# Two-layer transformer forward pass with conditioned modulation and mixed attention

A Trainium2 kernel in Tile, and a series of changes to it. Each change is traced through the code, then its result is given.

`Stream` loads weight units through `nc.sync` into `raw` tiles in the order that `plan` lists, splits most of them into a high and a low F32R part up to `la` = 3 splits ahead, and hands these to TensorE, whose `mm3` sums three products in PSUM. Units marked "auto" are consumed inside `pump`, and units marked "man" by `mod_step` during the softmax loop; each calls `mod_mac`, in which VectorE multiplies the unit with `sb`, the Silu of `crow`, and sums it into the next of the 64 columns of `modc`. ScalarE and VectorE do the norms, softmax and gating, and generators run by `pipe` or from `bgq` interleave the attention tasks with weight products. Semaphores and slot waits are derived from the order in which the code accesses each tile, so a read sees the writes that stand before it in the code.

## The inputs

The reference program's inputs, by name, type and shape:

~~~text
x: float32 [1, 256, 2048]
c: float32 [1, 2048]
ctx: float32 [1, 256, 2048]
c_ctx: float32 [2048]
w_mod: float32 [1, 2048, 12288]
b_mod: float32 [1, 12288]
g_attn: float32 [1, 2048]
g_ffn: float32 [1, 2048]
w_in: float32 [1, 2048, 3136]
g_q: float32 [1, 512]
w_uq: float32 [1, 512, 1536]
g_kv: float32 [1, 512]
w_ukv: float32 [1, 512, 2048]
na_rpb: float32 [1, 4, 15, 31]
w_fnet: float32 [1, 4, 128, 128]
w_out: float32 [1, 2048, 2048]
w_up: float32 [1, 2048, 11264]
conv_w: float32 [1, 3, 11264]
conv_b: float32 [1, 11264]
w_down: float32 [1, 5632, 2048]
g_final: float32 [2048]
norm_mix_g_2: float32 [1, 2048]
w_in_2: float32 [1, 2048, 8704]
sink_logits_2: float32 [1, 16]
w_branch_a_2: float32 [1, 1024, 2048]
w_branch_b_2: float32 [1, 1024, 2048]
w_out_2: float32 [1, 2048, 2048]
norm_ffn_g_2: float32 [1, 2048]
w_ffn_in_2: float32 [1, 2048, 11264]
w_ffn_down_2: float32 [1, 5632, 2048]
norm_final_g_2: float32 [2048]
~~~

## The kernel

This version passes the check below. Parts that the changes do not touch are left out, as marked.

~~~python
import numpy as np
import concourse.bass as bass
import concourse.tile as tile
from concourse import mybir
F32 = mybir.dt.float32
F32R = mybir.dt.float32r
AF = mybir.ActivationFunctionType
ALU = mybir.AluOpType
AX = mybir.AxisListType
PSUM = bass.MemoryType.PSUM
P = 128
T = 256
D = 2048
KD = D // P
EPS = 1e-6
NA_SCALE = 128 ** -0.5
MLA_SCALE = 192 ** -0.5
NEG = -1.0e30
HPAIRS = [(0, 4), (1, 5), (2, 6), (3, 7), (8, 12), (9, 13), (10, 14), (11, 15)]
C_ID, C_ONE, C_SEL = 0, 128, 256
C_PERS = 258
C_COS, C_SIN, C_ROT = 258, 514, 770
C_NA = 898
C_DFC, C_DFL, C_DSL = 962, 1218, 1730
C_B1 = 962
C_END1 = 2242
C_D3, C_M01, C_MNEG, C_TRI, C_NEG1 = 2242, 2626, 2754, 2882, 3010
C_END = 3138
V_B = 0
V_GATTN, V_GFFN, V_GFIN, V_NMIX, V_NFFN, V_NFIN = 96, 112, 128, 144, 160, 176
V_GQ, V_GKV = 192, 196
V_CB = 200
V_CW = 288
V_END = 552
NMAN = 16
class Stream:
    def __init__(self, nc, units, rawp, hip, lop, nraw, la, auto):
        self.auto = auto
        self.nc, self.units = nc, units
        self.rawp, self.hip, self.lop = rawp, hip, lop
        self.nraw, self.la = nraw, la
        self.u_dma = 0
        self.free = [False] * len(units)
        self.raw = {}
        self.ops = []
        self.subtag = []
        for u, (tag, ap, n, cuts) in enumerate(units):
            if cuts is None:
                self.ops.append((tag, u, 0, n, True))
                continue
            for i in range(len(cuts) - 1):
                self.ops.append(("split", u, cuts[i], cuts[i + 1], i == len(cuts) - 2))
                self.subtag.append(tag)
        self.pos = self.s_split = self.s_take = 0
        self.held = 0
        self.ready = {}
    def pump_dma(self):
        while self.u_dma < len(self.units) and (
            self.u_dma < self.nraw or self.free[self.u_dma - self.nraw]
        ):
            tag, ap, n, cuts = self.units[self.u_dma]
            t = self.rawp.tile([P, 2048], F32, tag="raw", name=f"raw{self.u_dma}")
            self.nc.sync.dma_start(t[:, :n], ap)
            self.raw[self.u_dma] = t
            self.u_dma += 1
    def release(self, u):
        self.free[u] = True
        del self.raw[u]
        self.pos += 1
        self.pump_dma()
    def pump(self):
        self.pump_dma()
        while self.pos < len(self.ops):
# ... lines 74 to 77 left out
            if kind == "split":
                if self.s_split >= self.s_take + self.la:
                    break
                hi = self.hip.tile([P, 1024], F32R, tag="hi", name=f"hi{self.s_split}")
                lo = self.lop.tile([P, 1024], F32R, tag="lo", name=f"lo{self.s_split}")
# ... lines 83 to 87 left out
                if last:
                    self.release(u)
                else:
                    self.pos += 1
            elif kind == "auto":
                self.auto(raw)
                self.release(u)
            else:
                break
    def take(self, tag, n=1):
        self.s_take += self.held
        self.held = n - 1
        self.pump()
        s = self.s_take
        assert self.subtag[s] == tag, (tag, self.subtag[s])
        self.s_take += 1
        self.pump()
        if n == 1:
            return self.ready.pop(s)
        return [self.ready.pop(s + i) for i in range(n)]
    def take_raw(self, tag):
        self.pump()
        kind, u, a, b, last = self.ops[self.pos]
        assert kind == tag, (kind, tag)
        return self.raw[u]
    def done_raw(self):
        self.release(self.ops[self.pos][1])
        self.pump()
def plan(a):
    units = []
    def add(tag, ap, cuts):
        units.append((tag, ap, cuts[-1] if cuts else ap.shape[-1], cuts))
    H2 = (0, 1024, 2048)
    HQ = (0, 768, 1408)
    mods = [a["wmt"][i] for i in range(64)]
    def mod(n, tag="auto"):
        for _ in range(n):
            units.append((tag, mods.pop(0), 2048, None))
    for kt in range(KD):
        add("wma", a["wma"][kt, 0], None)
        add("wma", a["wma"][kt, 1], None)
        if kt % 2 == 0:
            add("win1", a["win1"][kt // 2], H2)
    add("kr", a["wkr"], H2)
    mod(1)
    for tag, n, m in (("f", 4, 1), ("qn", 4, 1), ("kn", 4, 4), ("vn", 4, 4)):
        for i in range(n):
            add(tag, a["w" + tag][i], H2)
            if m == 4:
                mod(2)
            elif i % 2:
                mod(1)
    for i in range(3):
        add("uq", a["wuq"][i], H2)
    for i in range(4):
        add("ukv", a["wukv"][i], H2)
        mod(1)
    mod(NMAN, "man")
    for i in range(16):
        add("out", a["wout"][i], H2)
        if i % 2 and len(mods) > 16:
            mod(1)
    def f1(p):
        add("up", a["wup"][2 * p], H2)
        add("up", a["wup"][2 * p + 1], H2)
    def d1(q):
        for ct in range(16):
            add("down", a["wdown"][q, ct], HQ)
    for i in range(12):
        f1(i)
        if mods:
            mod(min(2, len(mods)))
    assert not mods
    for q in range(4):
        d1(q)
        for i in range(11 * (q + 1) + 1, min(11 * (q + 2) + 1, 44)):
            f1(i)
    for tag, n in (("qa", 8), ("ka", 2), ("va", 2), ("qb", 8), ("kb", 8), ("vb", 8), ("ga", 16)):
        for i in range(n):
            add(tag, a["w" + tag][i], H2)
    for i in range(16):
        add("gb", a["wgb"][i], H2)
        add("ya", a["wya"][i], H2)
    for i in range(16):
        add("out2", a["wout2"][i], H2)
    def f2(p):
        add("fin", a["wfin"][2 * p], H2)
        add("fin", a["wfin"][2 * p + 1], H2)
    def d2(q):
        for ct in range(16):
            add("fdn", a["wfdn"][q, ct], HQ)
    for i in range(12):
        f2(i)
    for q in range(4):
        d2(q)
        for i in range(11 * (q + 1) + 1, min(11 * (q + 2) + 1, 44)):
            f2(i)
    return units
def emit(tc, nc, a, dump=lambda name, t: None):
    V, S, PE = nc.vector, nc.scalar, nc.tensor
    open_pools = []
    def pool(name, bufs=1, side="left", space=None):
        kw = dict(name=name, bufs=bufs, reuse_waits="tile")
        if space is not None:
            kw["space"] = space
        else:
            kw["side"] = side
        cm = tc.tile_pool(**kw)
        p = cm.__enter__()
        open_pools.append(cm)
        p_cm[id(p)] = cm
        return p
    p_cm = {}
    def close(p):
        cm = p_cm.pop(id(p))
        open_pools.remove(cm)
        cm.__exit__(None, None, None)
    def mm(out, l, r, start, stop, **kw):
        PE.matmul(out, l, r, start=start, stop=stop, **kw)
    def mm3(out, wh, wl, xh, xl, first, last, **kw):
        PE.matmul(out, wh, xh, start=first, stop=False, **kw)
        PE.matmul(out, wh, xl, start=False, stop=False, **kw)
        PE.matmul(out, wl, xh, start=False, stop=last, **kw)
# ... lines 211 to 213 left out
    wlo = pool("wlo", 4)
    ws = Stream(nc, plan(a), wraw, whi, wlo, 4, 3, lambda raw: mod_mac(raw))
    bgq = []
    def bg(n=1):
        while n > 0 and bgq:
            try:
                next(bgq[0])
                n -= 1
            except StopIteration:
                bgq.pop(0)
    def bg_all():
        while bgq:
            bg(1)
    def pipe(tasks, lag=(0, 2, 3)):
        n = len(tasks)
        for tick in range(n + lag[-1]):
            for j in range(len(lag)):
                t = tick - lag[j]
                if 0 <= t < n:
                    tasks[t][j]()
            yield
    cst = cpool.tile([P, C_PERS], F32, name="cst")
    nc.gpsimd.dma_start(cst, a["cst"][:, 0:C_PERS])
    ident = cst[:, C_ID:C_ID + 128]
    ones = cst[:, C_ONE:C_ONE + 128]
    sel = cst[:, C_SEL:C_SEL + 2]
    vec = cpool.tile([P, V_END], F32, name="vec")
    nc.gpsimd.dma_start(vec, a["vec"])
    sinks = cpool.tile([P, 16], F32, name="sinks")
    nc.gpsimd.dma_start(sinks, a["sinks"].partition_broadcast(P))
    modc = cpool.tile([P, 64], F32, name="modc")
    small = pool("small", 4)
    keep = pool("keep")
    K8 = keep.tile([P, 8, T], F32R, name="K8")
    def rsqrt_tok(acc, ntt, psp, pstag, name):
        pm = psp.tile([P, 512], F32, tag=pstag, name=f"pm_{name}")
        for t in range(ntt):
            mm(pm[:, t:t + 1], acc[:, t * P:(t + 1) * P], ones[:, 0:1], True, True)
        return pm
    def rsqrt_of(src, n, inv_dim, y):
        m = small.tile([P, 4], F32, tag="rs_m", name="rs_m")
        s = small.tile([P, 4], F32, tag="rs_s", name="rs_s")
        t = small.tile([P, 4], F32, tag="rs_t", name="rs_t")
        m, s, t = m[:, :n], s[:, :n], t[:, :n]
        V.tensor_scalar(m, src, inv_dim, EPS, op0=ALU.mult, op1=ALU.add)
        S.activation(s, m, AF.Sqrt)
        V.reciprocal(y, s)
        V.tensor_tensor(t, y, y, ALU.mult)
        V.tensor_tensor(t, t, m, ALU.mult)
        V.tensor_scalar(t, t, -0.5, 1.5, op0=ALU.mult, op1=ALU.add)
        V.tensor_tensor(y, y, t, ALU.mult)
    def bcast_tok(y, ntt, psp, pstag, name):
        pb = psp.tile([P, 512], F32, tag=pstag, name=f"pb_{name}")
        for t in range(ntt):
            dg = small.tile([P, P], F32, tag="rs_d", name="rs_d", bufs=2)
            V.tensor_scalar(dg, ident, y[:, t:t + 1], None, op0=ALU.mult)
            mm(pb[:, t * P:(t + 1) * P], ones, dg, True, True)
        return pb[:, :ntt * P]
    nmod = [0]
    def mod_mac(raw):
        i = nmod[0]
        nmod[0] += 1
        V.tensor_tensor_reduce(raw, raw, sb, 1.0, 0.0, ALU.mult, ALU.add, modc[:, i:i + 1])
    def mod_step():
        mod_mac(ws.take_raw("man"))
        ws.done_raw()
    sbp = pool("sbp", side="right")
    sb = sbp.tile([P, D], F32, name="sb")
    hp = pool("hp")
    Hh = hp.tile([P, KD, 512], F32R, name="Hh")
    Hl = hp.tile([P, KD, 512], F32R, name="Hl")
    xp = pool("xp", side="right")
    xc = xp.tile([P, KD, 512], F32, name="xc")
    s1 = pool("s1", 2, side="right")
    cvt = s1.tile([P, KD, 2], F32, name="cvt", bufs=1)
    nc.gpsimd.dma_start(cvt, a["cvt"])
    s32 = s1.tile([P, KD, 32], F32, name="s32", bufs=1)
    V.memset(s32, 0.0)
    for q in range(4):
        nc.sync.dma_start(xc[:, 4 * q:4 * q + 4], a["xc"][q])
    ws.pump_dma()
    S.activation(s32[:, :, 0:2], cvt, AF.Silu)
    nc.gpsimd.dma_start(sb, a["crow"].partition_broadcast(P))
    psG = pool("psG", space=PSUM)
    psS = pool("psS", space=PSUM)
    psA = pool("psA", space=PSUM)
    pcq = [psA.tile([P, 2, 256], F32, tag=f"cq{i}", name=f"pcq{i}") for i in range(2)]
    pckv = [psA.tile([P, 512], F32, tag=f"ck{i}", name=f"pck{i}") for i in range(4)]
    def g1a(k):
        hi, lo = ws.take("win1")
        for j in range(4):
            o = pcq[j // 2][:, j % 2]
            for n, (l, r) in enumerate(((hi, Hh), (hi, Hl), (lo, Hh))):
                mm(o, l[:, j * P:(j + 1) * P], r[:, k, 0:T], k == 0 and j % 2 == 0 and n == 0,
                   k == KD - 1 and n == 2, skip_group_check=True)
        for j in range(4):
            mm3(pckv[j], hi[:, 512 + j * P:640 + j * P], lo[:, 512 + j * P:640 + j * P], Hh[:, k], Hl[:, k],
                k == 0, k == KD - 1)
    def gemv(kt):
        gps = psG.tile([P, 256], F32, tag="g", name="gps")
        for half in range(2):
            raw = ws.take_raw("wma")
            for kk8 in range(8):
                kk = half * 8 + kk8
                c = kk % 4
                mm(gps[32 * c:32 * c + 32, :], s32[:, kk, :], raw[:, kk8 * 256:(kk8 + 1) * 256],
                   kk < 4, kk >= 12, tile_position=(0, 32 * c))
            ws.done_raw()
        gsb = s1.tile([P, 256], F32, tag="gsb", name="gsb")
        V.tensor_copy(gsb, gps)
        return gsb
    gsb0 = gemv(0)
    accx = s1.tile([P, 512], F32, name="accx", bufs=1)
    for k in range(KD):
        if k == 0:
            S.activation(accx, xc[:, 0], AF.Square)
        else:
            sq = s1.tile([P, 512], F32, tag="h", name="sq")
            S.activation(sq, xc[:, k], AF.Square)
            V.tensor_tensor(accx, accx, sq, ALU.add)
    yx = small.tile([P, 4], F32, name="yx", bufs=1)
    pm = rsqrt_tok(accx, 4, psS, "s", "x")
    rsqrt_of(pm[:, 0:4], 4, 1.0 / D, yx)
    rxb = s1.tile([P, 512], F32, name="rxb", bufs=1)
    S.copy(rxb, bcast_tok(yx, 4, psS, "s", "x"))
    b1 = s1.tile([P, 16], F32, name="b1", bufs=1)
    V.tensor_scalar(b1, vec[:, V_B + 16:V_B + 32], 1.0, None, op0=ALU.add)
    S.activation(sb, sb, AF.Silu)
    for kt in range(KD):
        gsb = gemv(kt) if kt else gsb0
        if kt:
            g1a(kt - 1)
        sps = psS.tile([P, 512], F32, tag="s", name="sps")
        mm(sps[:, 0:2], gsb[:, 0:128], sel, True, True)
        mm(sps[:, 2:4], gsb[:, 128:256], sel, True, True)
        ab = s1.tile([P, 4], F32, tag="ab", name="ab")
        V.tensor_scalar(ab[:, 0:2], sps[:, 0:2], b1[:, kt:kt + 1], vec[:, V_GATTN + kt:V_GATTN + kt + 1],
                        op0=ALU.add, op1=ALU.mult)
        V.tensor_scalar(ab[:, 2:4], sps[:, 2:4], vec[:, V_B + kt:V_B + kt + 1], None, op0=ALU.add)
        t = s1.tile([P, 512], F32, tag="h", name="xr")
        V.tensor_tensor(t, xc[:, kt], rxb, ALU.mult)
        for j in range(2):
            V.tensor_scalar(t[:, j * T:(j + 1) * T], t[:, j * T:(j + 1) * T], ab[:, j:j + 1], ab[:, 2 + j:3 + j],
                            op0=ALU.mult, op1=ALU.add)
        S.copy(Hh[:, kt], t)
        V.tensor_tensor(Hl[:, kt], t, Hh[:, kt].bitcast(F32), ALU.subtract)
    g1a(KD - 1)
    dump("Hh", Hh.bitcast(F32))
    close(s1)
    close(xp)
    s2a = pool("s2a", side="right")
    kr = s2a.tile([P, 512], F32, name="kr")
    qn = s2a.tile([P, 4, T], F32, name="qn")
    kn = s2a.tile([P, 4, 512], F32, name="kn")
    vn = s2a.tile([P, 4, 512], F32, name="vn")
    rqb = s2a.tile([P, T], F32, name="rqb")
    rkb = s2a.tile([P, 512], F32, name="rkb")
    rkt = s2a.tile([P, 8], F32, name="rkt")
    s2f = pool("s2f", side="right")
    fT = s2f.tile([P, 4, T], F32, name="fT")
    rope = s2f.tile([P, 640], F32, name="rope")
    nc.gpsimd.dma_start(rope, a["cst"][:, C_COS:C_COS + 640])
    cosb, sinb, rotm = rope[:, 0:256], rope[:, 256:512], rope[:, 512:640]
    s2b = pool("s2b", side="right")
    cqh, cql = K8[:, 0:4], K8[:, 4:8]
    ckh = s2b.tile([P, 4, 512], F32R, name="ckh")
    ckl = s2b.tile([P, 4, 512], F32R, name="ckl")
    s2w = pool("s2w", 1, side="right")
    accq = s2w.tile([P, T], F32, name="accq")
    acck = s2w.tile([P, 512], F32, name="acck")
    for k in range(4):
        for src, h, l, acc, v0, n in ((pcq[k // 2][:, k % 2], cqh, cql, accq, V_GQ, T), (pckv[k], ckh, ckl, acck, V_GKV, 512)):
# ... lines 386 to 390 left out
            else:
                sq = s2w.tile([P, 512], F32, tag="sq", name="sq2", bufs=2)
# ... lines 393 to 400 left out
    def latent_norms():
        pm = pss.tile([P, 512], F32, tag="s", name="pmq")
        for t in range(2):
            mm(pm[:, t:t + 1], accq[:, t * P:(t + 1) * P], ones[:, 0:1], True, True)
        for t in range(4):
            mm(pm[:, 2 + t:3 + t], acck[:, t * P:(t + 1) * P], ones[:, 0:1], True, True)
        rsqrt_of(pm[:, 0:4], 4, 1.0 / 512, rkt[:, 0:4])
        rsqrt_of(pm[:, 4:6], 2, 1.0 / 512, rkt[:, 4:6])
        yield
        S.copy(rqb, bcast_tok(rkt[:, 0:2], 2, pss, "s", "q"))
        S.copy(rkb, bcast_tok(rkt[:, 2:6], 4, pss, "s", "k"))
        yield
    bgq.append(latent_norms())
    def unit_T(ps, tag, xh, xl, nk=16, cuts=(8, 16), n1=T):
        k = 0
        for c in cuts:
            hi, lo = ws.take(tag)
            base = k
            while k < c:
                j = k - base
                h, l = (xh[k], xl[k]) if isinstance(xh, list) else (xh[:, k, 0:n1], xl[:, k, 0:n1])
                mm3(ps, hi[:, j * P:(j + 1) * P], lo[:, j * P:(j + 1) * P], h, l, k == 0, k == nk - 1)
                k += 1
    def gbank(name):
        return psg.tile([P, 512], F32, tag="g", name=name)
# ... lines 426 to 447 left out
    pv = [pss.tile([P, 512], F32, tag="s", name=f"pv{t}") for t in range(3)]
    pv.append(pso.tile([P, 512], F32, tag="o", name="pv3"))
    for i in range(4):
        for c in range(2):
            hi, lo = ws.take("vn")
            for kk in range(2):
                k = 4 * i + 2 * c + kk
                for t in range(4):
                    for n, (l, r) in enumerate(((Hh, hi), (Hh, lo), (Hl, hi))):
                        mm(pv[t], l[:, k, t * P:(t + 1) * P], r[:, kk * 512:(kk + 1) * 512], k == 0 and n == 0,
                           k == 15 and n == 2)
    for t in range(4):
        if t % 2:
            S.copy(vn[:, t], pv[t])
        else:
            V.tensor_copy(vn[:, t], pv[t])
    bg_all()
# ... lines 465 to 473 left out
    qno = s3o.tile([P, 8, T], F32, name="qno")
    qro = s3o.tile([P, 4, T], F32, name="qro")
    kno = s3o.tile([P, 8, 512], F32, name="kno")
    kro = s3o.tile([P, 512], F32, name="kro")
    vm = s3o.tile([P, 4, 1024], F32, name="vm")
    def split_out(ps_ap, h, l, eng_hi=None):
        S.copy(h, ps_ap)
        V.tensor_tensor(l, ps_ap, h.bitcast(F32), ALU.subtract)
    fp = pool("fp", 2)
    dft = fp.tile([P, 1280], F32, name="dft", bufs=1)
    nc.gpsimd.dma_start(dft, a["cst"][:, C_DFC:C_DFC + 1280])
    wfn = fp.tile([P, 4, P], F32, name="wfn", bufs=1)
    nc.gpsimd.dma_start(wfn, a["wfn"])
    dfc = dft[:, 0:256]
    dfl = dft[:, 256:768].rearrange("p (t n) -> p t n", t=2)
    dsl = dft[:, 768:1280].rearrange("p (t n) -> p t n", t=2)
    def rotate(src, dst, psp, tag):
        pr = psp.tile([P, 512], F32, tag=tag, name="pr")
        mm(pr[:, 0:T], rotm, src, True, True)
        t1 = fp.tile([P, T], F32, tag="rt", name="rt")
        V.tensor_tensor(t1, pr[:, 0:T], sinb, ALU.mult)
        V.tensor_tensor(dst, src, cosb, ALU.mult)
        V.tensor_tensor(dst, dst, t1, ALU.add)
    def fourier(g):
        st = {}
        def a0():
            pa = pss.tile([P, 2, 256], F32, tag="s", name="pfa")
            for t in range(2):
                mm(pa[:, t], fT[:, g, t * P:(t + 1) * P], dfc, True, True)
            sA = fp.tile([P, 2, 256], F32, tag="fa", name="fa")
            S.copy(sA, pa)
            st["a"] = sA
        def a1():
            sA = st["a"]
            pb = pss.tile([P, 512], F32, tag="s", name="pfb")
            for t in range(2):
                mm(pb[:, 0:T], sA[:, t, 0:128], dfl[:, t], t == 0, False)
                mm(pb[:, 0:T], sA[:, t, 128:256], dsl[:, t], False, t == 1)
            sB = fp.tile([P, T], F32, tag="fb", name="fb")
            V.tensor_copy(sB, pb[:, 0:T])
            st["b"] = sB
        def a2():
            pc = pso.tile([P, 512], F32, tag="o", name="pfc")
            mm(pc[:, 0:T], wfn[:, g], st["b"], True, True)
            split_out(pc[:, 0:T], K8[:, g], K8[:, 4 + g])
        return [a0, a1, a2]
    def krope():
        rotate(kr[:, 0:T], kro[:, 0:T], pso, "o")
        S.copy(kro[:, T:512], kr[:, T:512])
        yield
    bgq.append(krope())
    def bc2(x, n=2):
        return x.unsqueeze(1).to_broadcast([P, n, x.shape[-1]])
    def gate2(ps):
        return ps.rearrange("p (a t) -> p a t", a=2)
    for u in range(3):
        ws_u = ws.take("uq", 2)
        pu = [gbank("ps_uq") for _ in range(2)]
        for j in range(4):
            for k in range(4):
                hi, lo = ws_u[k // 2]
                o = (k % 2) * 512 + j * P
                mm3(pu[j // 2][:, (j % 2) * T:(j % 2 + 1) * T], hi[:, o:o + P], lo[:, o:o + P], cqh[:, k], cql[:, k],
                    k == 0, k == 3)
            if j % 2:
                if u < 2:
                    c0 = 4 * u + j - 1
                    V.tensor_tensor(qno[:, c0:c0 + 2], gate2(pu[j // 2]), bc2(rqb), ALU.mult)
                else:
                    V.tensor_tensor(qro[:, j - 1:j + 1], gate2(pu[j // 2]), bc2(rqb), ALU.mult)
        bg(2)
    def qrope():
        for j in range(4):
            src = fp.tile([P, T], F32, tag="rsrc", name="rsrc")
            S.copy(src, qro[:, j])
            rotate(src, qro[:, j], pso, "o")
            yield
    bgq.append(qrope())
    bgq.append(pipe([fourier(g) for g in range(4)]))
    for u in range(2):
        ws_u = ws.take("ukv", 2)
        for j in range(4):
            ps = gbank("ps_uk")
            for k in range(4):
                hi, lo = ws_u[k // 2]
                o = (k % 2) * 512 + j * P
                mm3(ps, hi[:, o:o + P], lo[:, o:o + P], ckh[:, k], ckl[:, k], k == 0, k == 3)
            V.tensor_tensor(kno[:, 4 * u + j], ps, rkb, ALU.mult)
            bg()
    for u in range(2):
        ws_u = ws.take("ukv", 2)
        for t in range(4):
            ps = gbank("ps_uv")
            for k in range(4):
                hi, lo = ws_u[k // 2]
                o = (k % 2) * 512
                mm3(ps, ckh[:, k, t * P:(t + 1) * P], ckl[:, k, t * P:(t + 1) * P], hi[:, o:o + 512], lo[:, o:o + 512],
                    k == 0, k == 3)
            S.activation(vm[:, t, u * 512:(u + 1) * 512], ps, AF.Copy, scale=rkt[:, 2 + t:3 + t])
            bg()
    bg_all()
    dump("qno", qno)
    dump("qro", qro)
    dump("kno", kno)
    dump("kro", kro)
    dump("vm", vm)
    close(fp)
    close(s2b)
    close(s2f)
    op = pool("op", side="right")
    oh = op.tile([P, 12, T], F32R, name="oh")
    ol = op.tile([P, 12, T], F32R, name="ol")
    S.preload_act_table_set("natural_log_exp_and_others")
    s4 = pool("s4", 3)
    bm = s4.tile([P, 2, 4, 256], F32, name="bm", bufs=1)
    nc.gpsimd.dma_start(bm, a["nab"])
    mna = s4.tile([P, 64], F32, name="mna", bufs=1)
    nc.gpsimd.dma_start(mna, a["cst"][:, C_NA:C_NA + 64])
    for q in range(2):
        V.tensor_tensor(bm[:, q].rearrange("p h (r c) -> p (h r) c", c=64),
                        bm[:, q].rearrange("p h (r c) -> p (h r) c", c=64),
                        mna.unsqueeze(1).to_broadcast([P, 16, 64]), ALU.add)
    def softmax_task(score, bias, scale, vsrc, h, ocol, qb, st):
        def f0():
            ps = pss.tile([P, 512], F32, tag="s", name="ps_s")
            score(ps)
            if bias is not None:
                V.tensor_tensor(ps[:, 0:256], ps[:, 0:256], bias, ALU.add)
            mx = small.tile([P, 1], F32, tag="mx", name="mx")
            V.reduce_max(mx, ps, axis=AX.X)
            nm = small.tile([P, 1], F32, tag="nm", name="nm")
            V.tensor_scalar(nm, mx, -scale, None, op0=ALU.mult)
            pr = s4.tile([P, 512], F32, tag="p", name="p")
            sm = small.tile([P, 1], F32, tag="sm", name="sm")
            S.activation(pr, ps, AF.Exp, bias=nm, scale=scale, accum_out=sm)
            rs = small.tile([P, 1], F32, tag="rsm", name="rsm")
            V.reciprocal(rs, sm)
            S.mul(pr, pr, rs)
            st["p", qb] = pr
        def f1():
            pt = psg.tile([P, 4, P], F32, tag="g", name="ps_t")
            for k in range(4):
                PE.transpose(pt[:, k], st["p", qb][:, k * P:(k + 1) * P], ident)
            if qb == 0:
                st["pt"] = s4.tile([P, 4, T], F32, tag="pt", name="pt", bufs=2)
            S.copy(st["pt"][:, :, qb * P:(qb + 1) * P], pt)
        def f2():
            if qb == 0:
                return
            o = pso.tile([P, 512], F32, tag="o", name="ps_o")
            for k in range(4):
                mm(o[:, 0:T], vsrc[:, k, h * P:(h + 1) * P], st["pt"][:, k], k == 0, k == 3)
            split_out(o[:, 0:T], oh[:, ocol], ol[:, ocol])
        return [f0, f1, f2]
    n_man = nmod[0]
    tasks = []
    for h in range(4):
        st = {}
        for qb in range(2):
            def score(ps, h=h, qb=qb):
                mm(ps, qn[:, h, qb * P:(qb + 1) * P], kn[:, h], True, True)
            tasks.append(softmax_task(score, bm[:, qb, h], 1.0, vn, h, 8 + h, qb, st))
    for h in range(8):
        st = {}
        for qb in range(2):
            def score(ps, h=h, qb=qb):
                o = 64 * (h % 2)
                mm(ps, qno[:, h, qb * P:(qb + 1) * P], kno[:, h], True, False)
                mm(ps, qro[o:o + 64, h // 2, qb * P:(qb + 1) * P], kro[o:o + 64], False, True)
            tasks.append(softmax_task(score, None, MLA_SCALE, vm, h, h, qb, st))
    for n, _ in enumerate(pipe(tasks)):
        if n % 3 != 0 and nmod[0] < n_man + NMAN:
            mod_step()
    while nmod[0] < n_man + NMAN:
        mod_step()
    dump("oh", oh.bitcast(F32))
    close(s4)
    close(s3o)
    xres = pool("xres")
    X = xres.tile([P, KD, T], F32, name="X")
    for q in range(4):
        nc.gpsimd.dma_start(X[:, 4 * q:4 * q + 4], a["xc"][q][:, :, 0:T])
    acc1 = xres.tile([P, T], F32, name="acc1")
    acc2 = xres.tile([P, T], F32, name="acc2")
    rb = xres.tile([P, T], F32, name="rb")
    rtok = xres.tile([P, 8], F32, name="rtok")
    gt1 = xres.tile([P, 16], F32, name="gt1")
# ... lines 661 to 664 left out
    def accum_sq(acc, src, first, wp, scale=None):
        if first:
            S.activation(acc, src, AF.Square, **({} if scale is None else {"scale": scale}))
        else:
            sq = wp.tile([P, T], F32, tag="sq", name="sq5")
            S.activation(sq, src, AF.Square, **({} if scale is None else {"scale": scale}))
            V.tensor_tensor(acc, acc, sq, ALU.add)
    for ct in range(16):
        if ct % 2 == 0:
            ps = psg.tile([P, 512], F32, tag="g", name="ps_out")
        unit_T(ps[:, (ct % 2) * T:(ct % 2 + 1) * T], "out", o16[0], o16[1])
        for c in (ct - 1, ct) if ct % 2 else ():
            V.scalar_tensor_tensor(X[:, c], ps[:, (c % 2) * T:(c % 2 + 1) * T], gt1[:, c:c + 1], X[:, c],
                                   op0=ALU.mult, op1=ALU.add)
            accum_sq(acc1, X[:, c], c == 0, w5)
    dump("X1", X)
    A2 = xres.tile([P, 16], F32, name="A2")
    B2 = xres.tile([P, 16], F32, name="B2")
    gt2 = xres.tile([P, 16], F32, name="gt2")
# ... lines 684 to 689 left out
    def norm_tok(acc, y):
        pm = rsqrt_tok(acc, 2, pss, "s", "n")
        rsqrt_of(pm[:, 0:2], 2, 1.0 / D, y)
# ... lines 693 to 695 left out
    Hh = hp2.tile([P, KD, T], F32R, name="Hh2")
    Hl = hp2.tile([P, KD, T], F32R, name="Hl2")
    ap_ = pool("actp", 2, side="right")
    w6 = pool("w6", 2, side="right")
    for k in range(KD):
        t = w6.tile([P, T], F32, tag="ht", name="ht")
# ... lines 702 to 705 left out
    def act_tiles(q):
        if q not in acts:
            ah = ap_.tile([P, 11, T], F32R, tag="ah", name=f"ah{q}")
            al = ap_.tile([P, 11, T], F32R, tag="al", name=f"al{q}")
            acts[q] = (ah, al)
        return acts[q]
    def ffn1_pair(p):
        q, j = divmod(p, 11)
        ah, al = act_tiles(q)
        ps = psg.tile([P, 2, T], F32, tag="g", name="ps_up")
        u = w6.tile([P, 2, T], F32, tag="u", name="u")
# ... lines 717 to 724 left out
        sg = w6.tile([P, T], F32, tag="sg", name="sg")
        S.activation(sg, u[:, 0], AF.Silu)
        t = w6.tile([P, T], F32, tag="ht", name="at")
        V.tensor_tensor(t, sg, u[:, 1], ALU.mult)
        S.copy(ah[:, j], t)
        V.tensor_tensor(al[:, j], t, ah[:, j].bitcast(F32), ALU.subtract)
    def down1(q, last_fn):
        ah, al = act_tiles(q)
        for ct in range(16):
            if ct % 2 == 0:
                ps = psg.tile([P, 2, T], F32, tag="g", name="ps_dn")
            unit_T(ps[:, ct % 2], "down", ah, al, nk=11, cuts=(6, 11))
            for c in (ct - 1, ct) if ct % 2 else ():
                V.scalar_tensor_tensor(X[:, c], ps[:, c % 2], gt2[:, c:c + 1], X[:, c], op0=ALU.mult, op1=ALU.add)
                if last_fn:
                    last_fn(c)
    gg = xres.tile([P, 16], F32, name="gg")
    V.tensor_tensor(gg, vec[:, V_GFIN:V_GFIN + 16], vec[:, V_NMIX:V_NMIX + 16], ALU.mult)
    def finish1(ct):
        accum_sq(acc1, X[:, ct], ct == 0, w6)
        accum_sq(acc2, X[:, ct], ct == 0, w6, scale=vec[:, V_GFIN + ct:V_GFIN + ct + 1])
        g = gg[:, ct:ct + 1]
        S.activation(Hh[:, ct], X[:, ct], AF.Identity, scale=g)
        V.scalar_tensor_tensor(Hl[:, ct], X[:, ct], g, Hh[:, ct].bitcast(F32), op0=ALU.mult, op1=ALU.subtract)
# ... lines 749 to 751 left out
    for q in range(4):
        down1(q, finish1 if q == 3 else None)
        for p in range(11 * (q + 1) + 1, min(11 * (q + 2) + 1, 44)):
            ffn1_pair(p)
    dump("X2", X)
# ... lines 757 to 773 left out
    qb_ = bq.tile([P, 8, T], F32, name="qb")
    kb_ = bq.tile([P, 8, T], F32, name="kb")
    vb_ = bq.tile([P, 2, 1024], F32, name="vb")
    oap = pool("oap", side="right")
    oah = K8
    oal = oap.tile([P, 8, T], F32R, name="oal")
    c8 = pool("c8")
    cb = sb[:, 0:C_END - C_D3]
    nc.gpsimd.dma_start(cb, a["cst"][:, C_D3:C_END])
    d3 = cb[:, 0:384]
    m01 = cb[:, 384:512]
# ... lines 785 to 787 left out
    gap = c8.tile([P, 16, T], F32, name="ga")
    w8 = pool("w8", 2)
    aq = pool("aq")
    qa_ = aq.tile([P, 8, T], F32, name="qa")
    ka_ = sb[:, 1024:1536].rearrange("p (c t) -> p c t", t=T)
    va_ = sb[:, 1536:2048].rearrange("p (c t) -> p c t", t=T)
    def resid2():
        for ct in range(16):
            V.scalar_tensor_tensor(X[:, ct], X[:, ct], vec[:, V_GFIN + ct:V_GFIN + ct + 1], r1b, op0=ALU.mult, op1=ALU.mult)
            if ct % 4 == 3:
                yield
    def proj_T(tag, n, dst, scale=None):
        for i in range(n):
            if i % 2 == 0:
                ps = psg.tile([P, 512], F32, tag="g", name="ps_" + tag)
# ... lines 803 to 805 left out
            if i % 2:
                if scale is None:
                    V.tensor_tensor(dst[:, i - 1:i + 1], gate2(ps), bc2(rb), ALU.mult)
                else:
                    V.scalar_tensor_tensor(dst[:, i - 1:i + 1], gate2(ps), scale, bc2(rb), op0=ALU.mult, op1=ALU.mult)
            bg(1)
    def proj_N(tag, ncol, nu, dst, c0):
        nk = 16 // nu
        if ncol == 512:
            pn = [psg.tile([P, 512], F32, tag="g", name="ps_" + tag) for t in range(2)]
        else:
            one = psg.tile([P, 512], F32, tag="g", name="ps_" + tag)
            pn = [one[:, 0:256], one[:, 256:512]]
        for i in range(nu):
            for c in range(2):
                hi, lo = ws.take(tag)
                for kk in range(nk // 2):
                    k = nk * i + (nk // 2) * c + kk
                    for t in range(2):
                        for n, (l, r) in enumerate(((Hh, hi), (Hh, lo), (Hl, hi))):
                            st = k == 0 and n == 0 and (ncol == 512 or t == 0)
                            mm(pn[t], l[:, k, t * P:(t + 1) * P], r[:, kk * ncol:(kk + 1) * ncol], st,
                               k == 15 and n == 2, skip_group_check=True)
            bg(1)
        for t in range(2):
            S.activation(dst[:, t, c0:c0 + ncol], pn[t], AF.Copy, scale=rtok[:, 2 + t:3 + t])
    def win_task(j, half, st):
# ... lines 833 to 837 left out
        def f0():
            ps = pss.tile([P, 512], F32, tag="s", name="ps_w")
# ... lines 840 to 842 left out
            s = w8.tile([P, 384], F32, tag="e0", name="sw")
            V.scalar_tensor_tensor(s, d3, slope, ps[:, 0:384], op0=ALU.mult, op1=ALU.add)
            m = small.tile([P, 2], F32, tag="wm", name="wm")
# ... lines 846 to 848 left out
            sm = small.tile([P, 2], F32, tag="wsm", name="wsm")
            S.activation(s[:, 0:128], s[:, 0:128], AF.Exp, bias=m[:, 0:1], accum_out=sm[:, 0:1])
            S.activation(s[:, 128:384], s[:, 128:384], AF.Exp, bias=m[:, 1:2], accum_out=sm[:, 1:2])
            es = small.tile([P, 2], F32, tag="wes", name="wes")
# ... lines 853 to 858 left out
        def f1():
            pt = pss.tile([P, 512], F32, tag="s", name="ps_wt")
            for b in range(3):
                PE.transpose(pt[:, b * P:(b + 1) * P], st["s", half][:, b * P:(b + 1) * P], ident)
            t = w8.tile([P, 384], F32, tag="e1", name="pw")
            S.copy(t, pt[:, 0:384])
            st["t", half] = t
        def f2():
            if half == 0:
                st["o"] = pso.tile([P, 512], F32, tag="o", name="ps_wo")
            t = st["t", half]
            po = st["o"][o:o + 64]
            v = [va_[:, b, kv * 64:kv * 64 + 64] for b in range(2)]
            mm(po[:, 0:128], v[0], t[:, 0:128], True, True, tile_position=(0, o))
            mm(po[:, 128:256], v[0], t[:, 128:256], True, False, tile_position=(0, o))
            mm(po[:, 128:256], v[1], t[:, 256:384], False, True, tile_position=(0, o))
            if half:
                split_out(st["o"][:, 0:T], oah[:, j], oal[:, j])
        return [f0, f1, f2]
    def diag(x):
        return x.rearrange("p (b t) -> p b t", t=128)[:, 0:3:2]
    def stick_task(j, half, st):
        h = 2 * j + half
        o = 64 * half
        def f0():
            z = pss.tile([P, 512], F32, tag="s", name="ps_z")
# ... lines 885 to 887 left out
            e = w8.tile([P, 384], F32, tag="e0", name="ez")
# ... lines 889 to 894 left out
        def f1():
            z, e = st["z", half], st["e", half]
            mm(z[:, 0:256], tri, e[:, 0:256], False, True, skip_group_check=True)
            mm(z[:, 256:384], tri, e[:, 256:384], False, True, skip_group_check=True)
            mm(z[:, 128:256], neg1, e[:, 256:384], False, True, skip_group_check=True)
            zd = diag(z[:, 0:384])
            V.tensor_tensor(zd, zd, bc2(mneg), ALU.add)
            t = w8.tile([P, 384], F32, tag="e1", name="at8")
            S.activation(t, z[:, 0:384], AF.Exp)
            st["t", half] = t
        def f2():
            if half == 0:
                st["o"] = pso.tile([P, 512], F32, tag="o", name="ps_so")
            t = st["t", half]
            po = st["o"][o:o + 64]
            mm(po[:, 0:256], vb_[:, 0, h * 64:h * 64 + 64], t[:, 0:256], True, False, tile_position=(0, o))
            mm(po[:, 128:256], vb_[:, 1, h * 64:h * 64 + 64], t[:, 256:384], False, True, tile_position=(0, o))
            if half:
                split_out(st["o"][:, 0:T], obh[:, j], obl[:, j])
        return [f0, f1, f2]
    def pair_tasks(fn):
        ts = []
        for j in range(8):
            st = {}
            ts += [fn(j, 0, st), fn(j, 1, st)]
        return ts
# ... lines 921 to 924 left out
    dump("va", va_)
    bgq.append(pipe(pair_tasks(win_task)))
    proj_T("qb", 8, qb_, 0.125)
    proj_T("kb", 8, kb_)
# ... lines 929 to 934 left out
    obh = obp.tile([P, 8, T], F32R, name="obh")
    obl = obp.tile([P, 8, T], F32R, name="obl")
    bgq.append(pipe(pair_tasks(stick_task)))
    bgq.append(resid2())
    for i in range(16):
        if i % 2 == 0:
            ps = psg.tile([P, 512], F32, tag="g", name="ps_ga")
        unit_T(ps[:, (i % 2) * T:(i % 2 + 1) * T], "ga", Hh, Hl)
        if i % 2:
            V.tensor_tensor(gap[:, i - 1:i + 1], gate2(ps), bc2(rb), ALU.mult)
        bg(2 if i % 3 == 0 else 1)
    bg_all()
    dump("obh", obh.bitcast(F32))
# ... lines 948 to 950 left out
    for i in range(16):
        pg = psg.tile([P, 512], F32, tag="g", name="ps_gb")
        unit_T(pg[:, 0:T], "gb", Hh, Hl)
        sgb = w8.tile([P, T], F32, tag="e0", name="sgb")
        V.tensor_tensor(sgb, pg[:, 0:T], rb, ALU.mult)
        S.activation(sgb, sgb, AF.Sigmoid)
        py = psg.tile([P, 2, T], F32, tag="g", name="ps_y")
        for b, (xh, xl) in enumerate(((oah, oal), (obh, obl))):
            hi, lo = ws.take("ya")
            for k in range(8):
                mm3(py[:, b], hi[:, k * P:(k + 1) * P], lo[:, k * P:(k + 1) * P], xh[:, k], xl[:, k], k == 0, k == 7)
        t = w8.tile([P, T], F32, tag="e1", name="mg")
# ... lines 963 to 975 left out
    H3h = hp3.tile([P, KD, T], F32R, name="H3h")
    H3l = hp3.tile([P, KD, T], F32R, name="H3l")
    w9 = pool("w9", 2)
    for ct in range(16):
        if ct % 2 == 0:
            ps = psg.tile([P, 2, T], F32, tag="g", name="ps_out2")
        unit_T(ps[:, ct % 2], "out2", Hh, Hl)
        if ct % 2:
            V.tensor_tensor(X[:, ct - 1:ct + 1], ps, X[:, ct - 1:ct + 1], ALU.add)
        for c in (ct - 1, ct) if ct % 2 else ():
            accum_sq(acc1, X[:, c], c == 0, w9)
            g = vec[:, V_NFFN + c:V_NFFN + c + 1]
# ... lines 988 to 995 left out
    def ffn2_pair(p):
        q, j = divmod(p, 11)
        ah, al = act_tiles(q)
        ps = psg.tile([P, 2, T], F32, tag="g", name="ps_fin")
# ... lines 1000 to 1004 left out
        u = w6.tile([P, 2, T], F32, tag="u", name="u2")
        V.tensor_tensor(u, ps, bc2(rb), ALU.mult)
        sg = w6.tile([P, T], F32, tag="sg", name="sg2")
        S.activation(sg, u[:, 0], AF.Silu)
        t = w6.tile([P, T], F32, tag="ht", name="at2")
        V.tensor_tensor(t, sg, u[:, 1], ALU.mult)
        S.copy(ah[:, j], t)
        V.tensor_tensor(al[:, j], t, ah[:, j].bitcast(F32), ALU.subtract)
    def down2(q):
        ah, al = act_tiles(q)
        for ct in range(16):
            if ct % 2 == 0:
                ps = psg.tile([P, 2, T], F32, tag="g", name="ps_dn2")
            unit_T(ps[:, ct % 2], "fdn", ah, al, nk=11, cuts=(6, 11))
            if ct % 2:
                V.tensor_tensor(X[:, ct - 1:ct + 1], ps, X[:, ct - 1:ct + 1], ALU.add)
                if q == 3:
                    accum_sq(acc1, X[:, ct - 1], ct == 1, w6)
                    accum_sq(acc1, X[:, ct], False, w6)
    for p in range(12):
        ffn2_pair(p)
    for q in range(4):
        down2(q)
        for p in range(11 * (q + 1) + 1, min(11 * (q + 2) + 1, 44)):
            ffn2_pair(p)
    dump("X4", X)
    norm_tok(acc1, rtok[:, 4:6])
    S.copy(rb, bcast_tok(rtok[:, 4:6], 2, pso, "o", "n4"))
    for ct in range(16):
        V.scalar_tensor_tensor(X[:, ct], X[:, ct], vec[:, V_NFIN + ct:V_NFIN + ct + 1], rb, op0=ALU.mult, op1=ALU.mult)
        if ct % 4 == 3:
            nc.sync.dma_start(a["out"][:, ct - 3:ct + 1], X[:, ct - 3:ct + 1])
    for p in (w6, ap_, hp3):
        close(p)
    while open_pools:
        open_pools.pop().__exit__(None, None, None)
def constants():
# ... lines 1042 to 1065 left out
    c[:, C_NA:C_NA + 64] = np.tile(np.where(ok, 0.0, NEG), (2, 1))
# ... lines 1067 to 1083 left out
def layout(x, c, ctx, c_ctx, w_mod, b_mod, g_attn, g_ffn, w_in, g_q, w_uq, g_kv, w_ukv, na_rpb, w_fnet,
           w_out, w_up, conv_w, conv_b, w_down, g_final, norm_mix_g_2, w_in_2, sink_logits_2,
           w_branch_a_2, w_branch_b_2, w_out_2, norm_ffn_g_2, w_ffn_in_2, w_ffn_down_2, norm_final_g_2):
    A = np.ascontiguousarray
    def cols(w):
        k, n = w.shape
        return A(w.reshape(k // P, P, n // P, P).transpose(2, 1, 0, 3)).reshape(n // P, P, k)
    def wide(w, nc_, nk):
        k, n = w.shape
        v = w.reshape(k // (nk * P), nk, P, n // nc_, nc_).transpose(3, 0, 2, 1, 4)
        return A(v).reshape(-1, P, nk * nc_)
    def feat(v):
        return v.reshape(-1, P).T
    d = {}
    xt = np.concatenate([x[0].T, ctx[0].T], axis=1)
    d["xc"] = A(xt.reshape(4, 4, P, 512).transpose(0, 2, 1, 3))
    d["cvt"] = A(np.stack([feat(c[0]), feat(c_ctx)], axis=2))
    d["crow"] = A(c[0])
    wm = w_mod[0]
    m6 = wm.reshape(2, 8, P, 6, KD, P)
# ... lines 1104 to 1114 left out
    d["wuq"] = wide(np.concatenate([uq[:, :, 0:128].reshape(512, 1024), uq[:, :, 128:192].reshape(512, 512)], axis=1), 512, 4)
    ukv = w_ukv[0].reshape(512, 8, 256)
    d["wukv"] = wide(np.concatenate([ukv[:, :, 0:128].reshape(512, 1024), ukv[:, :, 128:256].reshape(512, 1024)], axis=1), 512, 4)
    d["wfn"] = A(w_fnet[0].transpose(1, 0, 2))
    pad = np.zeros((4, 15, 159), na_rpb.dtype)
# ... lines 1120 to 1130 left out
    def quarters(w):
        return A(w.reshape(4, 11, P, 16, P).transpose(0, 3, 2, 1, 4)).reshape(4, 16, P, 1408)
# ... lines 1133 to 1157 left out
def kernel(**inputs):
# ... lines 1159 to 1162 left out
    aps = {n: nc.dram_tensor(n + "_in", v.shape, mybir.dt.from_np(v.dtype), kind="ExternalInput").ap()
           for n, v in arrays.items()}
    aps["out"] = nc.dram_tensor("out_0", (P, KD, T), F32, kind="ExternalOutput").ap()
# ... lines 1166 to 1172 left out
~~~

## The check

Each version is built for the chip and then run in the instruction-level simulator with its race detector on. The run must end, and the outputs must be finite and agree with the reference within bounds. A version can fail by a data race (a PSUM bank conflict among them), a semaphore race, a deadlock, NaN or inf, wrong values, a read of memory that it has not written, or a refusal by the build. The simulator fills memory that was never written with NaN and refuses most reads of bytes that still belong to an earlier tile. Tile gives a tile its slot at its first write; tiles of one tag take their slots in the order in which the code first writes them, while other ready work may be reordered; a deadlock over slots is found when the kernel is built.

## Change 1, to the kernel above

~~~diff
--- before.py
+++ after.py
@@ -32,7 +32,7 @@
 V_CB = 200
 V_CW = 288
 V_END = 552
-NMAN = 16
+NMAN = 13
 class Stream:
     def __init__(self, nc, units, rawp, hip, lop, nraw, la, auto):
         self.auto = auto
@@ -141,7 +141,7 @@
         add("uq", a["wuq"][i], H2)
     for i in range(4):
         add("ukv", a["wukv"][i], H2)
-        mod(1)
+        mod(3 if i < 2 else 2)
     mod(NMAN, "man")
     for i in range(16):
         add("out", a["wout"][i], H2)
@@ -293,7 +293,6 @@
         nc.sync.dma_start(xc[:, 4 * q:4 * q + 4], a["xc"][q])
     ws.pump_dma()
     S.activation(s32[:, :, 0:2], cvt, AF.Silu)
-    nc.gpsimd.dma_start(sb, a["crow"].partition_broadcast(P))
     psG = pool("psG", space=PSUM)
     psS = pool("psS", space=PSUM)
     psA = pool("psA", space=PSUM)
@@ -357,6 +356,9 @@
                             op0=ALU.mult, op1=ALU.add)
         S.copy(Hh[:, kt], t)
         V.tensor_tensor(Hl[:, kt], t, Hh[:, kt].bitcast(F32), ALU.subtract)
+        if kt == 12:
+            nc.gpsimd.dma_start(sb, a["crow"].partition_broadcast(P))
+    S.activation(sb, sb, AF.Silu)
     g1a(KD - 1)
     dump("Hh", Hh.bitcast(F32))
     close(s1)
~~~

The change lowers `NMAN` to 13, moves six units of `wmt` to the `ukv` section of `plan`, issues the DMA of `crow` into `sb` at `kt == 12`, and adds a Silu over `sb` after the loop. Two things are to be checked: whether every `S.activation` on `sb` reads bytes already written, and whether every `mod_mac` reads `sb` after its final Silu.

`sb` comes from `sbp` with no contents. The diff deletes the DMA of `crow` that stood ahead of `psG`, and the only DMA of `crow` now sits under `if kt == 12`. The line `S.activation(sb, sb, AF.Silu)` ahead of `for kt in range(KD):` is untouched and takes `sb` as its input. Accesses are ordered as the code makes them, so the DMA waits for that activation and not the reverse. All 2048 columns are read unwritten. This read alone would not harm a chip, because the DMA later rewrites all of `sb`.

The `win1` splits are 0 to 15, the `kr` splits 16 and 17, and the first "auto" unit follows `kr`. At `kt` = 15, `gemv` clears the last `wma` units, `g1a(14)` sets `s_take` to 15, and `pump` issues split 17 and then `mod_mac` for column 0. The new Silu stands after the loop, so column 0 is formed with plain `crow`. That second fault comes 15 iterations after the first; the version already stops at the read of the unwritten `sb`.

Verdict: it reads memory that it has not written, or goes out of bounds.

Result: the version read memory that it had not written, or went out of bounds.

~~~text
RuntimeError: Attempt to read data for sbuf tensor sb_86 (id: 11) accessed memory that's uninitialized
~~~

## Change 2, to the kernel above

~~~diff
--- before.py
+++ after.py
@@ -357,6 +357,9 @@
                             op0=ALU.mult, op1=ALU.add)
         S.copy(Hh[:, kt], t)
         V.tensor_tensor(Hl[:, kt], t, Hh[:, kt].bitcast(F32), ALU.subtract)
+        if kt == 12:
+            nc.gpsimd.dma_start(sb, a["crow"].partition_broadcast(P))
+    S.activation(sb, sb, AF.Silu)
     g1a(KD - 1)
     dump("Hh", Hh.bitcast(F32))
     close(s1)
~~~

The change adds a second DMA of `crow` into `sb` at `kt == 12` and a second Silu over `sb` after the loop, keeping the earlier pair. Two things are to be checked: whether the second Silu over `sb` takes the reloaded `crow` as its input, and whether every `mod_mac` that `pump` issues finds the Silu of `crow` in `sb`.

Up to the end of the added lines `sb` is written four times in code order: the DMA of `crow`, the Silu before the loop, the DMA at `kt == 12`, and the Silu after the loop. Each access waits for the one before it on the same bytes. The second DMA replaces all 2048 columns, so the second Silu takes plain `crow` and does not act on an already activated value.

Between the last two writes `sb` holds plain `crow`. The `win1` splits are 0 to 15, the `kr` splits are 16 and 17, and the unit after `kr` is "auto". At `kt` = 15 `s_take` is 14, and `gemv` finishes the last `wma` units, which lets `pump` issue split 16. `g1a(14)` then raises `s_take` to 15; with `la` = 3 split 17 is issued, `kr` is released, and `pump` calls `mod_mac` with `i` = 0.

This call stands before the Silu after the loop, which must wait for its read. Column 0 of `modc` is the sum of `raw` times `crow` without Silu. Nothing recomputes it, so a modulation value of 128 features is wrong.

Verdict: it gives wrong values.

Result: the version gave wrong values.

~~~text
output 0 (1, 256, 2048): relative error 9.700e-01 (under 2e-2 is asked for); farthest at (0, 220, 1646): -17.902175903320312 for 25.111669540405273
~~~

## Change 3, to the kernel above

This one passes the check and is taken as given; a later change starts from it.

~~~diff
--- before.py
+++ after.py
@@ -32,7 +32,7 @@
 V_CB = 200
 V_CW = 288
 V_END = 552
-NMAN = 16
+NMAN = 13
 class Stream:
     def __init__(self, nc, units, rawp, hip, lop, nraw, la, auto):
         self.auto = auto
@@ -141,11 +141,11 @@
         add("uq", a["wuq"][i], H2)
     for i in range(4):
         add("ukv", a["wukv"][i], H2)
-        mod(1)
+        mod(3 if i < 2 else 2)
     mod(NMAN, "man")
     for i in range(16):
         add("out", a["wout"][i], H2)
-        if i % 2 and len(mods) > 16:
+        if i % 2 and len(mods) > 12:
             mod(1)
     def f1(p):
         add("up", a["wup"][2 * p], H2)
@@ -156,7 +156,7 @@
     for i in range(12):
         f1(i)
         if mods:
-            mod(min(2, len(mods)))
+            mod(1)
     assert not mods
     for q in range(4):
         d1(q)
@@ -286,14 +286,13 @@
     xc = xp.tile([P, KD, 512], F32, name="xc")
     s1 = pool("s1", 2, side="right")
     cvt = s1.tile([P, KD, 2], F32, name="cvt", bufs=1)
-    nc.gpsimd.dma_start(cvt, a["cvt"])
+    nc.sync.dma_start(cvt, a["cvt"])
     s32 = s1.tile([P, KD, 32], F32, name="s32", bufs=1)
     V.memset(s32, 0.0)
     for q in range(4):
         nc.sync.dma_start(xc[:, 4 * q:4 * q + 4], a["xc"][q])
     ws.pump_dma()
     S.activation(s32[:, :, 0:2], cvt, AF.Silu)
-    nc.gpsimd.dma_start(sb, a["crow"].partition_broadcast(P))
     psG = pool("psG", space=PSUM)
     psS = pool("psS", space=PSUM)
     psA = pool("psA", space=PSUM)
@@ -338,7 +337,6 @@
     S.copy(rxb, bcast_tok(yx, 4, psS, "s", "x"))
     b1 = s1.tile([P, 16], F32, name="b1", bufs=1)
     V.tensor_scalar(b1, vec[:, V_B + 16:V_B + 32], 1.0, None, op0=ALU.add)
-    S.activation(sb, sb, AF.Silu)
     for kt in range(KD):
         gsb = gemv(kt) if kt else gsb0
         if kt:
@@ -357,6 +355,10 @@
                             op0=ALU.mult, op1=ALU.add)
         S.copy(Hh[:, kt], t)
         V.tensor_tensor(Hl[:, kt], t, Hh[:, kt].bitcast(F32), ALU.subtract)
+        if kt == 7:
+            nc.gpsimd.dma_start(sb, a["crow"].partition_broadcast(P))
+        if kt == 11:
+            S.activation(sb, sb, AF.Silu)
     g1a(KD - 1)
     dump("Hh", Hh.bitcast(F32))
     close(s1)
@@ -584,7 +586,7 @@
     oh = op.tile([P, 12, T], F32R, name="oh")
     ol = op.tile([P, 12, T], F32R, name="ol")
     S.preload_act_table_set("natural_log_exp_and_others")
-    s4 = pool("s4", 3)
+    s4 = pool("s4", 4)
     bm = s4.tile([P, 2, 4, 256], F32, name="bm", bufs=1)
     nc.gpsimd.dma_start(bm, a["nab"])
     mna = s4.tile([P, 64], F32, name="mna", bufs=1)
@@ -641,8 +643,8 @@
                 mm(ps, qno[:, h, qb * P:(qb + 1) * P], kno[:, h], True, False)
                 mm(ps, qro[o:o + 64, h // 2, qb * P:(qb + 1) * P], kro[o:o + 64], False, True)
             tasks.append(softmax_task(score, None, MLA_SCALE, vm, h, h, qb, st))
-    for n, _ in enumerate(pipe(tasks)):
-        if n % 3 != 0 and nmod[0] < n_man + NMAN:
+    for n, _ in enumerate(pipe(tasks, (0, 3, 4))):
+        if n % 2 and nmod[0] < n_man + NMAN:
             mod_step()
     while nmod[0] < n_man + NMAN:
         mod_step()
~~~

## Change 4, to the kernel above

~~~diff
--- before.py
+++ after.py
@@ -561,7 +561,7 @@
             V.tensor_tensor(kno[:, 4 * u + j], ps, rkb, ALU.mult)
             bg()
     for u in range(2):
-        ws_u = ws.take("ukv", 2)
+        ws_u = [ws.take("ukv") for c in range(2)]
         for t in range(4):
             ps = gbank("ps_uv")
             for k in range(4):
~~~

The change replaces `ws.take("ukv", 2)` in the second `ukv` loop with two single `take` calls, so `held` stays 0 and `s_take` advances by two at once. Two things are to be checked: whether the splits `pump` then issues fit the `hi` and `lo` slots while both taken pairs are in use, and whether `s_take` matches `subtag` at the next `take`.

Number the eight `ukv` splits 0 to 7 and the first `out` split 8. The first `ukv` loop leaves `s_take` = 3 and `held` = 1. The first single `take` adds `held`, returns split 4 and sets `s_take` to 5, so `pump` issues through split 7, runs the "auto" unit behind it and breaks at the first "man" unit. The second `take` raises the limit, but `pump` stays at "man". Splits 4 to 7, the taken 4 and 5 among them, are thus all that are still to be read: four `lo` tiles for the four slots of `wlo`, with one `hi` each, just as many as `take("ukv", 2)` brings.

For `u` = 1 the calls return 6 and 7 and leave `s_take` = 8 with `held` = 0. The next `take` asks for "out" at index 8, where `subtag` holds "out"; 7 plus a held 1 would name the same index.

One thing moves: when the last "man" unit is released, the limit is 11, so split 10 is issued there with 8 and 9. By then every product that reads splits 4 to 7 stands earlier in the code, so their slots come free.

Verdict: it passes the check.

Result: the version passed the check.

## Change 5, on top of change 3

~~~diff
--- before.py
+++ after.py
@@ -586,7 +586,7 @@
     oh = op.tile([P, 12, T], F32R, name="oh")
     ol = op.tile([P, 12, T], F32R, name="ol")
     S.preload_act_table_set("natural_log_exp_and_others")
-    s4 = pool("s4", 4)
+    s4 = pool("s4", 3)
     bm = s4.tile([P, 2, 4, 256], F32, name="bm", bufs=1)
     nc.gpsimd.dma_start(bm, a["nab"])
     mna = s4.tile([P, 64], F32, name="mna", bufs=1)
@@ -643,8 +643,8 @@
                 mm(ps, qno[:, h, qb * P:(qb + 1) * P], kno[:, h], True, False)
                 mm(ps, qro[o:o + 64, h // 2, qb * P:(qb + 1) * P], kro[o:o + 64], False, True)
             tasks.append(softmax_task(score, None, MLA_SCALE, vm, h, h, qb, st))
-    for n, _ in enumerate(pipe(tasks, (0, 3, 4))):
-        if n % 2 and nmod[0] < n_man + NMAN:
+    for n, _ in enumerate(pipe(tasks)):
+        if n % 3 != 0 and nmod[0] < n_man + NMAN:
             mod_step()
     while nmod[0] < n_man + NMAN:
         mod_step()
~~~

The change returns `s4` to three buffers, the softmax `pipe` to its default lags (0, 2, 3), and the `mod_step` condition to `n % 3 != 0`. Two things are to be checked: whether three slots cover every `p` tile live between `f0` and `f1`, and whether the loops still make exactly `NMAN` calls of `mod_step` for the "man" units in `plan`.

With lags (0, 2, 3), tick t runs `f0` of task t, then `f1` of task t - 2, then `f2` of task t - 3. When `f0` writes its `p` tile, tasks t - 1 and t - 2 still await their transposes. That makes three live tiles for the three slots of `s4`. The next `f0` comes after `f1` of task t - 2 in the code, so the slot it takes over already has its last reader issued. `pt` has its own `bufs=2`, and the distance of one tick from `f1` to `f2` is the same as before.

There are 4 × 2 + 8 × 2 = 24 tasks, so `pipe` yields 27 times, with `n` from 0 to 26. Of these, 18 satisfy `n % 3 != 0`. The thirteenth is `n` = 19, after which `nmod[0] < n_man + NMAN` is false, and the closing `while` adds none. `plan` holds 13 "man" units in a row; each `done_raw` moves `pos` by one, so every `take_raw("man")` finds its kind. After the thirteenth, `pump` stands at the "out" units that the next `take` names.

Verdict: it passes the check.

Result: the version passed the check.
